# Hybrid mLSTM and block-attention layer with squared-ReLU MLP

A Trainium2 kernel in raw Bass, and a series of changes to it. Each change is traced through the code, then its result is given.

The sync engine loads weight tiles into four `raw` slots, counted by `landed`. For each step the scalar engine copies a piece into the ring `w_hi`, the vector engine writes the remainder into `w_lo`, and the tensor engine multiplies high and low parts in three products; `hi_made` and `lo_made` each count one per step, and so does `w_used`, except in `last_pair`. In the MLP, for each of two halves `f`, eight up blocks alternate between PSUM banks 4, 5 and 6, 7; the scalar engine reads them with `Relu` (`up_read`) and squares them (`up_squared`), and the vector engine transposes the squares into features. The down projection then runs 16 pairs for each of two column halves `n`: ten pairs take two steps, and the six in `SEVEN` take four steps with seven block products built from sums in `w_diff` and `raw`, counted by `diff_made`.

## The inputs

The reference program's inputs, by name, type and shape:

~~~text
x: float32 [1, 256, 2048]
norm_mix: float32 [1, 2048]
w_in: float32 [1, 2048, 10248]
b_if: float32 [1, 8]
norm_h_mlstm: float32 [1, 1024]
norm_q_moba: float32 [1, 128]
norm_k_moba: float32 [1, 128]
w_branch_a: float32 [1, 1024, 2048]
w_branch_b: float32 [1, 1024, 2048]
w_out: float32 [1, 2048, 2048]
norm_mlp: float32 [1, 2048]
w_up: float32 [1, 2048, 8192]
w_down: float32 [1, 8192, 2048]
~~~

## The kernel

This version passes the check below. Parts that the changes do not touch are left out, as marked.

~~~python
from contextlib import ExitStack
import concourse.bass as bass
from concourse import mybir
P = 128
S, D, FF = 256, 2048, 8192
M = S // P
NA, DK, DV = 4, 128, 256
NB, DH = 8, 128
L = 128
CAP = 15.0
EPS = 1e-6
N = 512
KT = D // P
KL = 4
KH = 2
RAW = 4
RING = 4
IF = 2 * NA
IF_COL = 2 * NA * DK + 2 * NA * DV
B_COL = IF_COL + IF
G_COL = B_COL + 3 * NB * DH
W_IN_COLS = [B_COL + N, IF_COL] + [B_COL + N * i for i in range(2, 6)] + [N * i for i in range(6)]
GATES = 1
NW = N + IF
N_WIN = len(W_IN_COLS)
NN = D // N
B_BRANCH = N_WIN
B_OUT = B_BRANCH + 3 * NN
LEAD = 3
B_UP = B_OUT + NN
SEVEN = (3, 5, 7, 9, 11, 13)
ORDER = ((0, 1, 2, 4, 3, 6, 5, 8, 7, 10, 9, 12, 11, 13, 14, 15), (0, 3, 1, 5, 2, 7, 4, 9, 6, 11, 8, 13, 10, 12, 14, 15))
PARTS = [[4 if i in SEVEN else 2 for i in ORDER[n]] for n in range(2)]
DOWN = sum(PARTS[0]) + sum(PARTS[1])
FB = 8 + DOWN // 8
OWN, SHARED = (4, 0), (0, 4)
MASKED = 30000.0
FAR = 1.0e30
F32 = mybir.dt.float32
F32R = mybir.dt.float32r
I32 = mybir.dt.int32
ALU = mybir.AluOpType
ACT = mybir.ActivationFunctionType
AX = mybir.AxisListType.X
QK_BLOCKS = [0, 1, 2, 3, 6, 7]
H_IF_ROWS, H_IF_COLS = 36, 48
H_IF = 43
B_SPREAD = 8
PAIRS = (46, 55, 83, 97)
def p_moba(h):
    return PAIRS[h // 2] + 4 * (h % 2)
def p_mlstm(h):
    return 87 + 6 * h
def p_sv(h):
    return 115 + 3 * h
H_QK = (65, 75, 79, 84)
H_HA = 133
FIRST = 6
FIRST_BANK = (4, 2, 5, 6, 7, 2)
VW = DV + 2
OA = NA * VW
def build(nc, x, norm_mix, w_in, b_if, norm_h, norm_q, norm_k, w_a, w_b, w_out, norm_mlp, w_up, w_down, out):
# ... lines 63 to 70 left out
    with ExitStack() as ctx:
        def sb(name, shape, dt=F32):
            return ctx.enter_context(nc.sbuf_tensor(name, shape, dt))
        def sem(name):
            return ctx.enter_context(nc.semaphore(name))
        def two_widths(name, slots, tiles, dt=F32):
            flat = sb(name, [P, slots * tiles * NW], dt)
            return (flat[:, slots * tiles * (NW - n):].rearrange("p (s t n) -> p s t n", s=slots, t=tiles) for n in (N, NW))
# ... lines 79 to 82 left out
        with nc.sbuf_tensor("ahead", [P, 4 * 384 + 2 * S], F32) as ahead:
            pass
        branch = sb("branch", [P, 16, 2, S], F32R)
        with nc.sbuf_tensor("attn", [P, 8192], F32) as attn:
# ... lines 87 to 93 left out
        with nc.sbuf_tensor("rows_r", [P, M, OA + NA * DV], F32R) as rows_r:
# ... lines 95 to 99 left out
        with nc.sbuf_tensor("sums_a", [P, 2, 3, 2, P], F32R) as sums_a, nc.sbuf_tensor("sums", [P, 4, P], F32) as sums:
# ... lines 101 to 103 left out
        with nc.sbuf_tensor("gate_r", [P, 2 * M * N], F32R) as gate_r:
# ... lines 105 to 122 left out
        with nc.sbuf_tensor("sums_b", [P, 4, 3, 2, P], F32R) as sums_b:
# ... lines 124 to 138 left out
        G_MIX, G_MLP, G_H, G_Q, G_K = 0, 16, 32, 40, 41
# ... lines 140 to 142 left out
        g_dram = nc.dram_tensor("g_rows_dram", (NA, S), F32).ap()
# ... lines 144 to 167 left out
        ps = ctx.enter_context(nc.psum_tensor("ps", [P, 8, 512], F32))
        def banks(a, b):
            return ps[:, a:b, :].rearrange("p b c -> p (b c)")
# ... lines 171 to 203 left out
        def gate_blk(n, a):
            return B_BRANCH + (2 * n + a if n < LEAD else 8 + a)
        def mix_blk(n):
            return B_BRANCH + (6 + n if n < 2 else 8 + n)
        def g_of(h):
            return g_all[h // 2][:, S * (h % 2):S * (h % 2) + S]
        def step_of(f, n, at, part=0):
            return 8 * (B_UP + FB * f + 8) + (sum(PARTS[0]) if n else 0) + sum(PARTS[n][:at]) + part
        def place_of(f, s):
            n = 0 if s < sum(PARTS[0]) else 1
            s -= n * sum(PARTS[0])
            at = 0
            while s >= PARTS[n][at]:
                s -= PARTS[n][at]
                at += 1
            return n, at, s
        def last_shared(n):
            return max(at for at in range(16) if PARTS[n][at] == 4)
        def sum_ops(i):
            q = SEVEN.index(i)
            return sums_a[:, q, :, :, :] if q < 2 else sums_b[:, q - 2, :, :, :]
        def diffs_before(f, n, at):
            return 2 * (len(SEVEN) * (2 * f + n) + sum(x == 4 for x in PARTS[n][:at]))
        def gate_kept(n):
            return 7 + n if n < LEAD else 12
        def gated(n):
            return 10 + n if n < 2 else 11 + n
        @block.sync
        def _(sp):
            def load(blk, k, src):
                if not isinstance(blk, int) or blk >= 1:
                    ahead = 2 if isinstance(blk, int) and blk == GATES + 1 and k < RAW - 1 else 0
                    sp.wait_ge(lo_made, 8 * blk - 8 + 2 * k + 2 + ahead)
                    if not isinstance(blk, int):
                        sp.sem_inc(slot_clear, 1)
                dst = raw_wide[:, k, :, :] if isinstance(blk, int) and blk == GATES else raw[:, k, :, :]
                sp.dma_start(dst, src).then_inc(landed[k], 16)
            first = slice(W_IN_COLS[0], W_IN_COLS[0] + N)
            for t in range(FIRST):
# ... lines 243 to 247 left out
                sp.dma_start(raw[:, t // KL, t % KL, :], w_in_t[:, t, first])\
                  .then_inc(landed[0] if t == KL - 1 else w_tile[t], 16)
            for k in range(FIRST // 2, 8):
                c = slice(2 * P * k, 2 * P * k + 2 * P)
                if k > FIRST // 2:
                    sp.dma_start(rows[:, :, c], x_t[:, :, c]).then_inc(x_landed[k], 16)
                if k == 3:
                    sp.dma_start(raw[:, 1, KH:KL, :], w_in_t[:, 6:8, first]).then_inc(landed[1], 16)
                if k == 4:
                    sp.dma_start(raw[:, 2, 0:KH, :], w_in_t[:, 8:10, first]).then_inc(fifth_landed, 16)
                if k == 5:
                    sp.dma_start(raw[:, 2, KH:KL, :], w_in_t[:, 10:12, first]).then_inc(landed[2], 16)
                if k == 7:
                    load(0, k // 2, w_in_t[:, KL * (k // 2):KL * (k // 2) + KL, first])
# ... lines 262 to 278 left out
            def gate_loads(n):
                for g in range(2):
                    for k in range(4):
                        load(gate_blk(n, g), k, w_in_t[:, KL * k:KL * k + KL, G_COL + D * g + N * n:G_COL + D * g + N * n + N])
            def mix_loads(n):
                for k in range(4):
                    w = w_b_t if k < 2 else w_a_t
                    load(mix_blk(n), k, w[:, KL * (k % 2):KL * (k % 2) + KL, N * n:N * n + N])
# ... lines 287 to 298 left out
            for f in range(2):
# ... lines 300 to 302 left out
                for n in range(2):
                    for at, i in enumerate(ORDER[n]):
                        k = at % RAW
                        if n == 0 and at < RAW:
                            sp.wait_ge(lo_made, 8 * (B_UP + FB * f + 7) + 2 * k + 2)
                        else:
                            was = (n, at - RAW) if at >= RAW else (0, 16 + at - RAW)
                            sp.wait_ge(lo_made, step_of(f, *was) + PARTS[was[0]][was[1]])
                        sp.dma_start(raw[:, k, :, :].rearrange("p (a b) n -> p a (b n)", b=2),
                                     w_down_t[:, 32 * f + 2 * i:32 * f + 2 * i + 2, 2 * N * n:2 * N * n + 2 * N])\
                          .then_inc(landed[k], 16)
            for m in range(M):
                sp.wait_ge(down_read, 5 + m)
# ... lines 316 to 323 left out
            def link(ins):
                steps[0] += 1
                ins.then_inc(pool_step, 1)
                pool.wait_ge(pool_step, steps[0])
# ... lines 328 to 344 left out
            def inverse_rms(out_ap, sum_ap, count, done):
                link(pool.tensor_scalar(sum_ap, sum_ap, 1.0 / count, EPS, ALU.mult, ALU.add))
                w = sum_ap.shape[-1]
                pool.tensor_tensor(out_ap, sum_ap, half_pow[:, 0:w], ALU.pow).then_inc(done, 1)
# ... lines 349 to 363 left out
        def _(act):
            act.dma_start(mix_rows[:, :], norm_mix[0].rearrange("(t p) -> t p", p=P)).then_inc(mix_landed, 16)
            def split_hi(blk, k):
                if isinstance(blk, int) and 8 * blk + k == 4:
                    act.wait_ge(fifth_landed, 16)
                else:
                    act.wait_ge(landed[k // 2], 16 * (blk if blk < B_UP + FB else blk - DOWN // 8 + 8) + 16)
                if not isinstance(blk, int) or 8 * blk + k >= RING:
                    ahead = 1 if isinstance(blk, int) and blk == GATES + 1 and k < RING - 1 else 0
                    act.wait_ge(w_used, 8 * blk + k - RING + 1 + ahead)
                wide = isinstance(blk, int) and blk == GATES
                src, dst = (raw_wide, hi_wide) if wide else (raw, w_hi)
                act.activation(dst[:, k % RING, :, :], src[:, k // 2, KH * (k % 2):KH * (k % 2) + KH, :],
                               ACT.Copy).then_inc(hi_made, 1)
            def keep_rows(g, dst, func=ACT.Copy):
                act.wait_ge(w_used, 8 * g + 8)
                for m in range(M):
                    if g == GATES:
# ... lines 382 to 386 left out
            def keep_vb(g):
                act.wait_ge(w_used, 8 * g + 8)
                c = slice(N * (g - 4), N * (g - 4) + N)
                act.activation(v0_hi[:, c], ps[:, 2 * (g % 2), :], ACT.Copy, scale=rstd[:, 0:1])
                act.activation(vb[:, 1, c], ps[:, 2 * (g % 2) + 1, :], ACT.Copy,
                               scale=rstd[:, 1:2]).then_inc(vb_hi, 1)
            def keep_va(g):
                act.wait_ge(w_used, 8 * g + 8)
                h = 2 * (g - 8)
                for m in range(M):
                    last = act.activation(va[:, m, h:h + 2, 0:DV],
                                          ps[:, 2 * (g % 2) + m, :].rearrange("p (h c) -> p h c", c=DV), ACT.Copy,
                                          scale=rstd[:, m:m + 1])
                last.then_inc(va_hi, 1)
# ... lines 401 to 412 left out
            def exps_moba(h):
                act.wait_ge(low_made, h + 1)
                act.activation(prob[:, h % 4, 0:128], prob[:, h % 4, 0:128], ACT.Exp, scale=-1.0,
                               bias=low[:, h % 2, 0:1], accum_out=psum_p[:, h % 2, 0:1])
                act.activation(prob[:, h % 4, 128:384], prob[:, h % 4, 128:384], ACT.Exp, scale=-1.0,
                               bias=low[:, h % 2, 1:2], accum_out=psum_p[:, h % 2, 1:2]).then_inc(p_made, 1)
            def exps_mlstm(h):
                act.wait_ge(arg_made, h + 1)
                e = e_t[:, h % 2, :]
                diag = e.rearrange("p (b c) -> p b c", c=128)[:, 0:3:2, :]
                act.activation(diag, diag, ACT.Exp, scale=-1.0)
                act.activation(e[:, 128:256], g_of(h)[:, 128:256], ACT.Exp, scale=-1.0,
                               bias=cols[:, 2, h:h + 1]).then_inc(e_made, 1)
# ... lines 426 to 524 left out
            def merged_hi(n):
                act.wait_ge(mg_turned, n + 1)
                for i in range(2):
                    act.activation(merged[:, 4 * n + 2 * i:4 * n + 2 * i + 2, 0, :],
                                   ps[:, 4 + i, :].rearrange("p (t c) -> p t c", t=2), ACT.Copy).then_inc(mg_hi, 1)
# ... lines 530 to 579 left out
            def down_hi(f, s):
# ... lines 581 to 588 left out
                if part == 0:
                    act.wait_ge(landed[k], 16 * (B_UP + 16 * f + 8 + 4 * n + at // RAW) + 16)
                elif part >= 2:
                    act.wait_ge(diff_made, diffs_before(f, n, at) + part - 1)
                act.wait_ge(w_used, g - RING + 1)
                act.activation(dst[:, 0:src.shape[-1]], src, ACT.Copy).then_inc(hi_made, 1)
            def up_jobs(f, i):
                blk0, j = B_UP + FB * f, (i - 12) // 8
                u, at = j % 2, (i - 12) % 8
                feat = (branch, merged)[j // 4 % 2]
                if j < 8 and at == 0:
                    act.wait_ge(w_used, 8 * (blk0 + j) + 8)
                    if j == 0:
                        act.wait_ge(x2_scaled, 1)
                        if f == 1:
                            act.wait_ge(shared_read, 2)
                    for m in range(M):
                        last = act.activation(up_pos[:, N * m:N * m + N], ps[:, 4 + 2 * u + m, :], ACT.Relu,
                                              scale=x2_r[:, m:m + 1])
                    last.then_inc(up_read, 1)
                if j < 8 and at == 1:
                    act.wait_ge(up_read, 8 * f + j + 1)
                    act.activation(up_sq, up_pos, ACT.Square).then_inc(up_squared, 1)
                if j < 8 and at == 6:
                    act.wait_ge(up_turned, 8 * f + j + 1)
                    act.activation(feat[:, 4 * (j % 4):4 * (j % 4) + 4, 0, :],
                                   banks(2 * u, 2 * u + 2).rearrange("p (t c) -> p t c", t=4), ACT.Copy).then_inc(up_hi, 1)
                if at == 0 and 2 * j - 1 in SEVEN:
                    q, t = SEVEN.index(2 * j - 1), 4 * j - 2
                    act.wait_ge(pair_sum, len(SEVEN) * f + q + 1)
                    act.activation((branch, merged)[t // 16][:, t % 16, 0, P:S], sums[:, 0, :], ACT.Copy)
                    act.activation(sum_ops(2 * j - 1)[:, :, 0, :], sums[:, 1:4, :], ACT.Copy).then_inc(pair_hi, 1)
            for f in range(2):
                blk0 = B_UP + FB * f
                for i in range(12, 64 + DOWN + (12 if f == 0 else 0)):
# ... lines 624 to 630 left out
                    for n in range(2):
                        if 8 * blk0 + i == step_of(f, n, last_shared(n), 3) + 3:
                            act.wait_ge(w_used, step_of(f, n, last_shared(n), 3) + 1)
                            act.activation(part_sums[:, 0, :], ps[:, SHARED[n], :], ACT.Copy).then_inc(first_kept, 1)
        @block.vector
        def _(dve):
            steps = [0]
            def link(ins):
                steps[0] += 1
                ins.then_inc(dve_step, 1)
                dve.wait_ge(dve_step, steps[0])
            def split_lo(blk, k):
                dve.wait_ge(hi_made, 8 * blk + k + 1)
                wide = isinstance(blk, int) and blk == GATES
                src, hi, lo = (raw_wide, hi_wide, lo_wide) if wide else (raw, w_hi, w_lo)
                dve.tensor_tensor(lo[:, k % RING, :, :], src[:, k // 2, KH * (k % 2):KH * (k % 2) + KH, :],
                                  hi[:, k % RING, :, :].bitcast(F32), ALU.subtract).then_inc(lo_made, 1)
            def turned_lo(dst, tiles, b0, gain):
                for i, t in enumerate(tiles):
                    last = dve.scalar_tensor_tensor(
                        out=dst[:, t, 1, :], in0=ps[:, b0 + i // 2, S * (i % 2):S * (i % 2) + S],
                        scalar=g_col[:, gain + i:gain + i + 1], in1=dst[:, t, 0, :].bitcast(F32),
                        op0=ALU.mult, op1=ALU.subtract)
                return last
# ... lines 655 to 670 left out
            def if_rows():
                lo, hi = slice(0, L), slice(L, 2 * L)
                link(dve.scalar_tensor_tensor(out=lf[:, :], in0=gi[:, 1, :], scalar=0.0, in1=t_l[:, :],
                                              op0=ALU.min, op1=ALU.subtract))
                for c in (lo, hi):
                    link(dve.tensor_tensor_scan(bcum[:, c], ones_r[:, :], lf[:, c], 0.0, ALU.mult, ALU.add))
                link(dve.tensor_tensor(a_r[:, :], gi[:, 0, :], bcum[:, :], ALU.subtract))
            def if_max_rows():
                lo, hi = slice(0, L), slice(L, 2 * L)
                link(dve.tensor_tensor_scan(g_r[:, lo], a_r[:, lo], a_r[:, lo], 0.0, ALU.max, ALU.max))
                link(dve.tensor_scalar(lw_r[:, :], a_r[:, lo], bcum[:, L - 1:L], None, ALU.add))
                link(dve.tensor_tensor(m1[:, :], bcum[:, L - 1:L], g_r[:, L - 1:L], ALU.add))
                link(dve.tensor_tensor_scan(g_r[:, hi], a_r[:, hi], a_r[:, hi], m1[:, 0:1], ALU.max, ALU.max))
                dve.tensor_tensor(m_r[:, :], bcum[:, :], g_r[:, :], ALU.add).then_inc(if_dve, 1)
            def jobs(H):
# ... lines 686 to 769 left out
                for j, p in enumerate(PAIRS):
# ... lines 771 to 777 left out
                    if H == p + 22:
                        dve.wait_ge(pt_hi_made, j + 1)
                        two = slice(2 * (j % 2), 2 * (j % 2) + 2)
                        dve.tensor_tensor(pt_lo[:, two, 0:256], probT[:, two, 0:256], pt_hi.bitcast(F32),
                                          ALU.subtract).then_inc(pt_lo_made, 1)
                    if H == p + 26:
                        dve.wait_ge(hb_hi, j + 1)
                        hb = branch[:, NB + 2 * j:NB + 2 * j + 2, :, :]
                        dve.tensor_tensor(hb[:, :, 1, :], ps[:, 6, :].rearrange("p (h t) -> p h t", h=2),
                                          hb[:, :, 0, :].bitcast(F32), ALU.subtract).then_inc(hb_lo, 1)
                for h in range(NA):
                    e = e_t[:, h % 2, :]
                    if H == p_mlstm(h) + 5:
# ... lines 791 to 794 left out
                        dve.scalar_tensor_tensor(out=e[:, 256:384], in0=g_of(h)[:, 128:256], scalar=cols[:, 1, h:h + 1],
                                                 in1=late[:, :], op0=ALU.subtract, op1=ALU.max).then_inc(arg_made, 1)
                    if H == p_mlstm(h) + 9:
                        dve.wait_ge(e_made, h + 1)
                        dve.wait_ge(st_made, h + 1)
                        dve.tensor_tensor(e, e, ps[:, (7, 5)[h % 2], 0:384], ALU.mult).then_inc(prod_made, 1)
                    if H == p_mlstm(h) + 13:
                        dve.wait_ge(wt_hi, h + 1)
                        dve.tensor_tensor(wt_lo[h], e, wt[:, h, :].bitcast(F32), ALU.subtract).then_inc(wt_made, 1)
                    if H == p_sv(h) + 5:
                        dve.wait_ge(num_kept, h + 1)
                        dve.tensor_copy(den[:, :, h], ps[:, 4:6, DV:DV + 1].rearrange("p m c -> p (m c)"))\
                           .then_inc(den_kept, 1)
                for b in (4, 5):
                    if H == 8 * b + 13:
                        dve.wait_ge(vb_hi, b - 3)
                        dve.scalar_tensor_tensor(
                            out=v0_lo[b - 4], in0=ps[:, 2 * (b % 2), :], scalar=rstd[:, 0:1],
                            in1=v0_hi[:, N * (b - 4):N * (b - 4) + N].bitcast(F32), op0=ALU.mult,
                            op1=ALU.subtract).then_inc(kept[b % 2], 1)
                for b in (8, 9):
                    if H == 8 * b + 13:
# ... lines 817 to 853 left out
            def gated_b(n):
                dve.wait_ge(w_used, 8 * mix_blk(n) + 4)
                dve.wait_ge(kept[1], gate_kept(n))
                g = gates[n]
                for m in range(M):
                    last = dve.tensor_tensor(g[:, 1, m, :], g[:, 1, m, :], ps[:, m, :], ALU.mult)
                last.then_inc(kept[0], 1)
            def gated_a(n):
                dve.wait_ge(w_used, 8 * mix_blk(n) + 8)
                g = gates[n]
                for m in range(M):
# ... lines 865 to 878 left out
            def merged_lo(n):
                for i in range(2):
                    dve.wait_ge(mg_hi, 2 * n + i + 1)
                    mg = merged[:, 4 * n + 2 * i:4 * n + 2 * i + 2, :, :]
                    dve.tensor_tensor(mg[:, :, 1, :], ps[:, 4 + i, :].rearrange("p (t c) -> p t c", t=2),
                                      mg[:, :, 0, :].bitcast(F32), ALU.subtract).then_inc(mg_lo, 1)
            dve.memset(probT[:, 0, 0:P], 0.0).then_inc(zeros_made, 1)
            dve.wait_ge(g_turned, 1)
# ... lines 887 to 891 left out
            for t in range(FIRST):
                dve.wait_ge(xh_made, t + 1)
                dve.scalar_tensor_tensor(out=xT[:, t, 1, :], in0=ps[:, FIRST_BANK[t], 0:S],
                                         scalar=g_col[:, G_MIX + t:G_MIX + t + 1], in1=xT[:, t, 0, :].bitcast(F32),
                                         op0=ALU.mult, op1=ALU.subtract).then_inc(xl_made, 1)
                if t == 1:
                    dve.wait_ge(w_tile[1], 16)
                    dve.tensor_copy(w_hi[:, 0, 1, S:N], raw[:, 0, 1, S:N]).then_inc(right_hi, 1)
                    dve.wait_ge(right_hi, 1)
                dve.wait_ge(hi_made if t % 2 else tile_hi, t // 2 + 1)
                dve.tensor_tensor(w_lo[:, t // 2, t % 2, :], raw[:, t // KL, t % KL, :],
                                  w_hi[:, t // 2, t % 2, :].bitcast(F32), ALU.subtract)\
                   .then_inc(lo_made if t % 2 else tile_lo, 1)
            for k in range(FIRST // 2, 8):
                dve.wait_ge(xh_made, FIRST // 2 + k + 1)
# ... lines 907 to 920 left out
            for H in range(8 * B_OUT + 8, 8 * B_UP + 12):
                for i in range(NN):
                    if H == 8 * (B_OUT + i) + 11:
                        dve.wait_ge(w_used, 8 * (B_OUT + i) + 8)
                        dve.wait_ge(xr_landed, 16)
                        for m in range(M):
                            r = rows[:, m, N * i:N * i + N]
                            last = dve.tensor_tensor(r, r, ps[:, 2 * (i % 2) + m, :], ALU.add)
                        last.then_inc(kept[i % 2], 1)
                    x2 = rows[:, :, N * i:N * i + N]
                    if H == 8 * (B_OUT + i) + 12:
                        dve.wait_ge(kept[i % 2], 15 + i // 2)
                        turn_blocks(banks(4, 6) if i < 3 else banks(0, 2), x2, 0, 8)
                    if H == 8 * (B_OUT + i) + 13:
                        turn_blocks(banks(4, 6) if i < 3 else banks(0, 2), x2, 8, 16, x2_turned)
                    if H == 8 * (B_OUT + i) + 14:
                        dve.wait_ge(x2_hi, i + 1)
                        turned_lo(xT, range(4 * i, 4 * i + 4), 4 if i < 3 else 0, G_MLP + 4 * i).then_inc(x2_lo, 1)
                if H == 8 * B_UP + 8:
                    dve.wait_ge(x2_summed, NN)
                    link(dve.tensor_reduce(x2_ms[:, :], x2_ss[:, :, :], AX, ALU.add))
                    dve.tensor_scalar(x2_ms[:, :], x2_ms[:, :], 1.0 / D, EPS, ALU.mult, ALU.add).then_inc(x2_meaned, 1)
                split_lo(H // 8, H % 8)
            def down_lo(f, s):
                n, at, part = place_of(f, s)
                g, k = step_of(f, n, at, part), at % RAW
                flat = raw[:, k, :, :].rearrange("p t n -> p (t n)")
                quarters = raw[:, k, :, :]
                if PARTS[n][at] == 2:
                    src = flat[:, 1024 * part:1024 * part + 1024]
                else:
                    src = (flat[:, 1024:2048], flat[:, 0:N], w_diff, flat[:, N:N + 1024])[part]
                    diffs = w_diff.rearrange("p (a n) -> p a n", n=N)
                    if part == 0:
                        dve.wait_ge(landed[k], 16 * (B_UP + 16 * f + 8 + 4 * n + at // RAW) + 16)
                        if n == 0:
                            dve.wait_ge(up_squared, 8 * f + 8)
                        before = [step_of(f, n, x, 2) for x in range(at) if PARTS[n][x] == 4]
                        if before or n == 1:
                            dve.wait_ge(lo_made, (before[-1] if before else step_of(f, 0, last_shared(0), 2)) + 1)
                        dve.tensor_tensor(diffs, quarters[:, 1:4:2, :], quarters[:, 0:2, :],
                                          ALU.subtract).then_inc(diff_made, 1)
                    if part == 1:
                        dve.wait_ge(diff_made, diffs_before(f, n, at) + 1)
                        link(dve.tensor_tensor(quarters[:, 1, :], quarters[:, 3, :], diffs[:, 0, :], ALU.subtract))
                    if part == 2:
                        dve.tensor_tensor(quarters[:, 2, :], quarters[:, 2, :], quarters[:, 1, :],
                                          ALU.subtract).then_inc(diff_made, 1)
                w = src.shape[-1]
                hi, lo = (t[:, g % RING, :, :].rearrange("p t n -> p (t n)")[:, 0:w] for t in (w_hi, w_lo))
                dve.wait_ge(hi_made, g + 1)
                dve.tensor_tensor(lo, src, hi.bitcast(F32), ALU.subtract).then_inc(lo_made, 1)
            def up_jobs(f, i):
                j, at = (i - 12) // 8, (i - 12) % 8
                u = j % 2
                feat = (branch, merged)[j // 4 % 2]
                turned = banks(2 * u, 2 * u + 2)
                squared = up_sq.rearrange("p (m n) -> p m n", m=M)
                if j < 8 and 2 <= at < 6:
                    if at == 2:
                        dve.wait_ge(up_squared, 8 * f + j + 1)
                    turn_blocks(turned, squared, 4 * at - 8, 4 * at - 4, up_turned if at == 5 else None)
                if j < 8 and at == 6:
                    dve.wait_ge(up_hi, 8 * f + j + 1)
                    ft = feat[:, 4 * (j % 4):4 * (j % 4) + 4, :, :]
                    dve.tensor_tensor(ft[:, :, 1, :], turned.rearrange("p (t c) -> p t c", t=4),
                                      ft[:, :, 0, :].bitcast(F32), ALU.subtract).then_inc(up_lo_made, 1)
                if at == 7 and 2 * j + 1 in SEVEN:
                    a11, a21, a12, a22 = (ps[:, 2 * u + 1, P * c:P * c + P] for c in range(4))
                    link(dve.tensor_copy(sums[:, 3, :], a21))
                    dve.tensor_tensor(sums[:, 2, :], a11, sums[:, 3, :], ALU.subtract)
                    link(dve.tensor_tensor(sums[:, 0, :], sums[:, 3, :], a22, ALU.add))
                    link(dve.tensor_tensor(sums[:, 1, :], sums[:, 0, :], a11, ALU.subtract))
                    dve.tensor_tensor(sums[:, 3, :], a12, sums[:, 1, :], ALU.subtract).then_inc(pair_sum, 1)
                if at == 1 and 2 * j - 1 in SEVEN:
                    q, t = SEVEN.index(2 * j - 1), 4 * j - 2
                    dve.wait_ge(pair_hi, len(SEVEN) * f + q + 1)
                    a, ops = (branch, merged)[t // 16][:, t % 16, :, P:S], sum_ops(2 * j - 1)
                    dve.tensor_tensor(a[:, 1, :], sums[:, 0, :], a[:, 0, :].bitcast(F32), ALU.subtract)
                    dve.tensor_tensor(ops[:, :, 1, :], sums[:, 1:4, :], ops[:, :, 0, :].bitcast(F32),
                                      ALU.subtract).then_inc(pair_lo, 1)
            def out_rows(m, n):
                return rows[:, m, 2 * N * n:2 * N * n + 2 * N]
# ... lines 1004 to 1016 left out
            def add_own(f, n):
                dve.wait_ge(w_used, step_of(f, n, 15, 1) + 1)
                for m in range(M):
                    r, b = out_rows(m, n), OWN[n] + 2 * m
                    dve.tensor_tensor(r, r, banks(b, b + 2), ALU.add).then_inc(down_read, 1)
            def add_last():
                r0, r1 = out_rows(0, 1), out_rows(1, 1)
                dve.wait_ge(w_used, step_of(1, 1, 14, 1) + 1)
                link(dve.tensor_tensor(r1[:, N:2 * N], r1[:, N:2 * N], ps[:, OWN[1] + 3, :], ALU.add))
                for i, r in enumerate((r0[:, 0:N], r0[:, N:2 * N], r1[:, 0:N])):
                    dve.wait_ge(bank_done, i + 1)
                    dve.tensor_tensor(r, r, ps[:, OWN[1] + i, :], ALU.add).then_inc(down_read, 1)
                for c in range(2):
                    dve.wait_ge(bank_done, 4 + c)
                    r = r1[:, N + S * c:N + S * c + S]
                    dve.tensor_tensor(r, r, ps[:, SHARED[1] + c, 0:S], ALU.add).then_inc(down_read, 1)
            for f in range(2):
                blk0 = B_UP + FB * f
                for i in range(12, 64 + DOWN + (12 if f == 0 else 0)):
                    up_jobs(f, i)
                    if i < 64:
                        split_lo(blk0 + i // 8, i % 8)
                    elif i < 64 + DOWN:
                        down_lo(f, i - 64)
                    else:
                        split_lo(blk0 + FB + (i - 64 - DOWN) // 8, i % 8)
                    for n in range(2):
                        end = step_of(f, n, last_shared(n), 3)
                        if 8 * blk0 + i in (end + 3, end + 4):
                            add_shared(f, n, 8 * blk0 + i == end + 4)
                        if 8 * blk0 + i == step_of(f, n, 15, 1) + 3:
                            add_own(f, n)
            add_last()
        @block.tensor
        def _(pe):
            def half_rows(blk, k, b0, feat, t0, start=False, stop=False, first_done=None, stop_m=None):
                pe.wait_ge(lo_made, 8 * blk + k + 1)
                for m in range(M):
                    for i in range(KH):
                        t, s = t0 + i, k % RING
                        hi = feat[:, t, 0, P * m:P * m + P]
                        lo = feat[:, t, 1, P * m:P * m + P]
                        first, end = start and i == 0, (stop or m == stop_m) and i == KH - 1
                        o = ps[:, b0 + m, :] if isinstance(b0, int) else \
                            ps[:, bass.ds(b0 + m, 1), :].rearrange("p a c -> p (a c)")
                        pe.matmul(o, hi, w_hi[:, s, i, :], start=first, stop=False)
                        pe.matmul(o, hi, w_lo[:, s, i, :], start=False, stop=False)
                        last = pe.matmul(o, lo, w_hi[:, s, i, :], start=False, stop=end)
                    if m == 0 and first_done is not None:
                        last.then_inc(first_done, 1)
                last.then_inc(w_used, 1)
            def three(bank, a_hi, a_lo, w_at, start, end, cols=slice(0, N), out=slice(0, N)):
                s, c = w_at
                pe.matmul(ps[:, bank, out], a_hi, w_hi[:, s, c, cols], start=start, stop=False)
                pe.matmul(ps[:, bank, out], a_hi, w_lo[:, s, c, cols], start=False, stop=False)
                return pe.matmul(ps[:, bank, out], a_lo, w_hi[:, s, c, cols], start=False, stop=end)
            def feature(t, m):
                return (branch, merged)[t // 16][:, t % 16, :, P * m:P * m + P]
            def whole_pair(f, n, at):
                i = ORDER[n][at]
                for part in range(2):
                    g = step_of(f, n, at, part)
                    pe.wait_ge(lo_made, g + 1)
                    for m in range(M):
                        if n == 0 and at == 0 and part == 0:
                            pe.wait_ge(up_read, 8 * f + 7 + m)
                        a = feature(2 * i + part, m)
                        for c in range(2):
                            last = three(OWN[n] + 2 * m + c, a[:, 0, :], a[:, 1, :], (g % RING, c), at == 0 and part == 0,
                                         at == 15 and part == 1 or (f, n, at, part, m, c) == (1, 1, 14, 1, 1, 1))
                    last.then_inc(w_used, 1)
            def seven_pair(f, n, at):
                i = ORDER[n][at]
                own, shared = OWN[n], SHARED[n]
                first, end = PARTS[n][:at].count(4) == 0, at == last_shared(n)
                a11, a21, a12, a22 = (feature(2 * i + t, m) for t in range(2) for m in range(M))
                s1, ops = a21, sum_ops(i)
                s2, s3, s4 = (ops[:, c, :, :] for c in range(3))
                g = step_of(f, n, at)
                pe.wait_ge(lo_made, g + 1)
                three(own, a12[:, 0, :], a12[:, 1, :], (g % RING, 0), False, False)
                three(own + 1, s4[:, 0, :], s4[:, 1, :], (g % RING, 1), False, False).then_inc(w_used, 1)
                g += 1
                pe.wait_ge(lo_made, g + 1)
                if first and n == 0:
                    pe.wait_ge(up_lo_made, 8 * f + 8)
                elif first:
                    pe.wait_ge(down_read, 4 * f + 2)
                three(shared, a11[:, 0, :], a11[:, 1, :], (g % RING, 0), first, end).then_inc(w_used, 1)
                g += 1
                pe.wait_ge(lo_made, g + 1)
                three(shared + 1, s1[:, 0, :], s1[:, 1, :], (g % RING, 0), first, end)
                three(shared + 3, s3[:, 0, :], s3[:, 1, :], (g % RING, 1), first, end).then_inc(w_used, 1)
                g += 1
                pe.wait_ge(lo_made, g + 1)
                three(shared + 2, s2[:, 0, :], s2[:, 1, :], (g % RING, 0), first, end)
                three(own + 2, a22[:, 0, :], a22[:, 1, :], (g % RING, 1), False, False).then_inc(w_used, 1)
            def last_pair():
                i, g = ORDER[1][15], step_of(1, 1, 15)
                pe.wait_ge(lo_made, g + 2)
                for m, c in ((0, 0), (0, 1), (1, 0)):
                    for part in range(2):
# ... lines 1119 to 1128 left out
            def gate_rows(k):
                pe.wait_ge(lo_made, 8 * GATES + k + 1)
                cols_of = (slice(0, IF + S), slice(IF + S, NW))
                for m in range(M):
                    for i in range(KH):
# ... lines 1134 to 1140 left out
                        for o, c in zip(out_of, cols_of):
                            last = pe.matmul(o, lo, hi_wide[:, s, i, c], start=False, stop=t == KT - 1)
                last.then_inc(w_used, 1)
            def turn(dst_bank, col, src):
                r, c = src.shape
                return pe.transpose(ps[0:c, dst_bank, col:col + r], src, ident[0:r, 0:r])
            def turn_rows(b0, tiles, src, done):
                for i, t in enumerate(tiles):
                    for m in range(M):
                        last = turn(b0 + i // 2, S * (i % 2) + P * m, src[:, m, P * t:P * t + P])
                last.then_inc(done, 1)
            def turn_x(k):
                pe.wait_ge(x_landed[k], 16)
                pe.wait_ge(xl_made, {3: 1, 4: 3, 5: 4, 6: 5, 7: 7}[k])
                turn_rows(4 + (k + 1) % 4, (2 * k, 2 * k + 1), rows, x_turned)
            def turn_tile(t):
                pe.wait_ge(x_tile[t], 16)
                if t == 5:
                    pe.wait_ge(xl_made, 2)
                for m in range(M):
                    last = turn(FIRST_BANK[t], P * m, rows[:, m, P * t:P * t + P])
                last.then_inc(x_turned, 1)
            def tile_rows(t):
                def product(part, w, first):
                    for m in range(M):
                        done = pe.matmul(ps[:, m, :], xT[:, t, part, P * m:P * m + P], w[:, t // 2, t % 2, :],
                                         start=first, stop=False)
                    return done
# ... lines 1169 to 1174 left out
                product(1, w_hi, False)
                pe.wait_ge(lo_made if t % 2 else tile_lo, t // 2 + 1)
                return product(0, w_lo, False)
            def step_rows(k):
                def product(part, w, last):
                    for i in range(KH):
                        for m in range(M):
                            done = pe.matmul(ps[:, m, :], xT[:, 2 * k + i, part, P * m:P * m + P],
                                             w[:, k % RING, i, :], start=False, stop=last and i == KH - 1)
                    return done
# ... lines 1185 to 1188 left out
                product(1, w_hi, False)
                pe.wait_ge(lo_made, k + 1)
                return product(0, w_lo, k == 7)
            def beside(p):
# ... lines 1193 to 1245 left out
            def keep_warm(n):
                for _ in range(n):
                    pe.matmul(ps[:, 0, 0:P], probT[:, 0, 0:P], probT[:, 0, 0:P], start=True, stop=True)
# ... lines 1249 to 1256 left out
            for b in range(N_WIN):
# ... lines 1258 to 1263 left out
                for k in range(8):
                    if b == 0 and 2 * k < FIRST:
                        for t in (2 * k, 2 * k + 1):
# ... lines 1267 to 1269 left out
                            if t + 2 < FIRST:
                                turn_tile(t + 2)
                        last.then_inc(w_used, 1)
                        if k == 2:
                            turn_x(4)
                    elif b == 0:
                        step_rows(k).then_inc(w_used, 1)
                        if k < 6:
                            turn_x(k + 2)
# ... lines 1279 to 1287 left out
            def gate_rows_of(n):
                for a in range(2):
                    pe.wait_ge(kept[a], gate_kept(n) - 1)
                    for k in range(8):
                        half_rows(gate_blk(n, a), k, 2 * a, xT, 2 * k, start=k == 0, stop=k == 7)
                        beside(8 * gate_blk(n, a) + k)
# ... lines 1294 to 1305 left out
            gate_rows_of(3)
            mix_rows_of(2)
            mix_rows_of(3)
            for i in range(NN):
                pe.wait_ge(kept[i % 2], 14 + i // 2)
                for k in range(8):
                    if i == 0:
                        pe.wait_ge(mg_lo, k + 1)
                    half_rows(B_OUT + i, k, 2 * (i % 2), merged, 2 * k, start=k == 0, stop=k == 7)
            for f in range(2):
                blk0 = B_UP + FB * f
                for j in range(8):
                    if j >= 2:
                        pe.wait_ge(up_read, 8 * f + j - 1)
                    elif f == 1:
                        pe.wait_ge(shared_read, 2)
                    for k in range(8):
                        if f == 0 and j == 0 and k in (0, 6):
                            pe.wait_ge(x2_lo, 3 + k // 6)
                        half_rows(blk0 + j, k, 4 + 2 * (j % 2), xT, 2 * k, start=k == 0, stop=k == 7)
                for n in range(2):
                    if n == 1:
                        pe.wait_ge(shared_read, 2 * f + 1)
                    for at, i in enumerate(ORDER[n]):
                        if n == 0:
                            pe.wait_ge(up_lo_made, 8 * f + i // 2 + 1)
                        if i in SEVEN:
                            if n == 0:
                                pe.wait_ge(pair_lo, len(SEVEN) * f + SEVEN.index(i) + 1)
                            seven_pair(f, n, at)
                        elif (f, n, at) == (1, 1, 15):
                            last_pair()
                        else:
                            whole_pair(f, n, at)
_INS = ['x', 'norm_mix', 'w_in', 'b_if', 'norm_h_mlstm', 'norm_q_moba', 'norm_k_moba', 'w_branch_a', 'w_branch_b',
        'w_out', 'norm_mlp', 'w_up', 'w_down']
_OUTS = [((1, S, D), 'float32')]
def kernel(**inputs):
    import numpy as _np
    import concourse.bacc as _bacc
    from concourse import mybir as _mybir
    from concourse.bass_utils import run_bass_kernel_spmd as _run
    nc = _bacc.Bacc("TRN2", target_bir_lowering=False, num_devices=1)
    arrays, args = {}, []
    for name in _INS:
        a = _np.ascontiguousarray(inputs[name])
        arrays[f"in_{name}_dram"] = a
        args.append(nc.dram_tensor(f"in_{name}_dram", a.shape, _mybir.dt.from_np(a.dtype), kind="ExternalInput").ap())
    for i, (shape, dtype) in enumerate(_OUTS):
        dt = _mybir.dt.from_np(_np.dtype(dtype))
        args.append(nc.dram_tensor(f"out_{i}_dram", shape, dt, kind="ExternalOutput").ap())
# ... lines 1357 to 1361 left out
~~~

## The check

Each version is built for the chip and then run in the instruction-level simulator with its race detector on. The run must end, and the outputs must be finite and agree with the reference within bounds. A version can fail by a data race (a PSUM bank conflict among them), a semaphore race, a deadlock, NaN or inf, wrong values, a read of memory that it has not written, or a refusal by the build. The simulator fills memory that was never written with NaN and refuses most reads of bytes that still belong to an earlier tile.

## Change 1, to the kernel above

~~~diff
--- before.py
+++ after.py
@@ -29,7 +29,7 @@
 LEAD = 3
 B_UP = B_OUT + NN
 SEVEN = (3, 5, 7, 9, 11, 13)
-ORDER = ((0, 1, 2, 4, 3, 6, 5, 8, 7, 10, 9, 12, 11, 13, 14, 15), (0, 3, 1, 5, 2, 7, 4, 9, 6, 11, 8, 13, 10, 12, 14, 15))
+ORDER = ((0, 1, 2, 4, 6, 3, 5, 8, 7, 10, 9, 11, 12, 13, 14, 15), (0, 3, 1, 5, 2, 7, 4, 9, 6, 11, 8, 13, 10, 12, 14, 15))
 PARTS = [[4 if i in SEVEN else 2 for i in ORDER[n]] for n in range(2)]
 DOWN = sum(PARTS[0]) + sum(PARTS[1])
 FB = 8 + DOWN // 8
@@ -945,31 +945,33 @@
                 n, at, part = place_of(f, s)
                 g, k = step_of(f, n, at, part), at % RAW
                 flat = raw[:, k, :, :].rearrange("p t n -> p (t n)")
-                quarters = raw[:, k, :, :]
                 if PARTS[n][at] == 2:
                     src = flat[:, 1024 * part:1024 * part + 1024]
                 else:
                     src = (flat[:, 1024:2048], flat[:, 0:N], w_diff, flat[:, N:N + 1024])[part]
-                    diffs = w_diff.rearrange("p (a n) -> p a n", n=N)
-                    if part == 0:
-                        dve.wait_ge(landed[k], 16 * (B_UP + 16 * f + 8 + 4 * n + at // RAW) + 16)
-                        if n == 0:
-                            dve.wait_ge(up_squared, 8 * f + 8)
-                        before = [step_of(f, n, x, 2) for x in range(at) if PARTS[n][x] == 4]
-                        if before or n == 1:
-                            dve.wait_ge(lo_made, (before[-1] if before else step_of(f, 0, last_shared(0), 2)) + 1)
-                        dve.tensor_tensor(diffs, quarters[:, 1:4:2, :], quarters[:, 0:2, :],
-                                          ALU.subtract).then_inc(diff_made, 1)
-                    if part == 1:
-                        dve.wait_ge(diff_made, diffs_before(f, n, at) + 1)
-                        link(dve.tensor_tensor(quarters[:, 1, :], quarters[:, 3, :], diffs[:, 0, :], ALU.subtract))
-                    if part == 2:
-                        dve.tensor_tensor(quarters[:, 2, :], quarters[:, 2, :], quarters[:, 1, :],
-                                          ALU.subtract).then_inc(diff_made, 1)
                 w = src.shape[-1]
                 hi, lo = (t[:, g % RING, :, :].rearrange("p t n -> p (t n)")[:, 0:w] for t in (w_hi, w_lo))
                 dve.wait_ge(hi_made, g + 1)
                 dve.tensor_tensor(lo, src, hi.bitcast(F32), ALU.subtract).then_inc(lo_made, 1)
+                if PARTS[n][at] == 4 and part == 1:
+                    quarters = raw[:, k, :, :]
+                    dve.wait_ge(lo_made, g)
+                    dve.tensor_tensor(quarters[:, 2, :], quarters[:, 2, :], quarters[:, 1, :],
+                                      ALU.subtract).then_inc(diff_made, 1)
+            def first_sums(f, n, at):
+                quarters = raw[:, at % RAW, :, :]
+                diffs = w_diff.rearrange("p (a n) -> p a n", n=N)
+                before = [step_of(f, n, x, 2) for x in range(at) if PARTS[n][x] == 4]
+                dve.wait_ge(landed[at % RAW], 16 * (B_UP + 16 * f + 8 + 4 * n + at // RAW) + 16)
+                if before:
+                    dve.wait_ge(lo_made, before[-1] + 1)
+                elif n == 1:
+                    dve.wait_ge(lo_made, step_of(f, 0, last_shared(0), 2) + 1)
+                else:
+                    dve.wait_ge(up_squared, 8 * f + 8)
+                dve.tensor_tensor(diffs, quarters[:, 1:4:2, :], quarters[:, 0:2, :], ALU.subtract).then_inc(diff_made, 1)
+                dve.wait_ge(diff_made, diffs_before(f, n, at) + 1)
+                link(dve.tensor_tensor(quarters[:, 1, :], quarters[:, 3, :], diffs[:, 0, :], ALU.subtract))
             def up_jobs(f, i):
                 j, at = (i - 12) // 8, (i - 12) % 8
                 u = j % 2
@@ -1037,6 +1039,9 @@
                     if i < 64:
                         split_lo(blk0 + i // 8, i % 8)
                     elif i < 64 + DOWN:
+                        n, at, part = place_of(f, i - 64)
+                        if part == PARTS[n][at] - 1 and at < 15 and PARTS[n][at + 1] == 4:
+                            first_sums(f, n, at + 1)
                         down_lo(f, i - 64)
                     else:
                         split_lo(blk0 + FB + (i - 64 - DOWN) // 8, i % 8)
@@ -1078,13 +1083,23 @@
                     g = step_of(f, n, at, part)
                     pe.wait_ge(lo_made, g + 1)
                     for m in range(M):
-                        if n == 0 and at == 0 and part == 0:
-                            pe.wait_ge(up_read, 8 * f + 7 + m)
                         a = feature(2 * i + part, m)
                         for c in range(2):
                             last = three(OWN[n] + 2 * m + c, a[:, 0, :], a[:, 1, :], (g % RING, c), at == 0 and part == 0,
                                          at == 15 and part == 1 or (f, n, at, part, m, c) == (1, 1, 14, 1, 1, 1))
                     last.then_inc(w_used, 1)
+            def first_pair(f):
+                i, g = ORDER[0][0], step_of(f, 0, 0)
+                pe.wait_ge(up_lo_made, 8 * f + i // 2 + 1)
+                for m in range(M):
+                    pe.wait_ge(up_read, 8 * f + 7 + m)
+                    for part in range(2):
+                        pe.wait_ge(lo_made, g + part + 1)
+                        a = feature(2 * i + part, m)
+                        for c in range(2):
+                            last = three(OWN[0] + 2 * m + c, a[:, 0, :], a[:, 1, :], ((g + part) % RING, c), part == 0, False)
+                        if m == M - 1:
+                            last.then_inc(w_used, 1)
             def seven_pair(f, n, at):
                 i = ORDER[n][at]
                 own, shared = OWN[n], SHARED[n]
~~~

This reorders `ORDER[0]`, moves the sums of four-part pairs into `first_sums` one step ahead, drops the `up_read` wait from `whole_pair`, and defines `first_pair`. Two things are to be checked: whether the first `start` matmuls into banks 4 to 7 come after the scalar engine's `up_read` reads of them, and whether `w_diff` is rewritten only after its previous readers finish, adjacent four-part pairs included.

In the up phase, block 7 of `f = 0` fills banks 6 and 7. Its `Relu` stands at `i = 68` of the scalar loop and waits for `w_used` 288, the count that block 7 completes. `first_pair` holds the `up_read` waits, but no line calls it; `whole_pair(0, 0, 0)` runs without them. It waits for `up_lo_made` 1, which is block 0, and for `lo_made` 289.

The vector engine makes that step at `i = 64`. Its wait for `up_squared` 7 at `i = 62` covers block 6 in banks 4 and 5, but its wait for 8 comes only at `i = 70`. The printed waits of `down_hi` for step 288 name `landed` and `w_used` 285. Nothing orders the `m = 1` matmul into bank 6 against the `Relu` reading bank 6, a collision by the Trainium skill's PSUM page.

For `w_diff`, pairs 3 and 5 are now adjacent at positions 5 and 6. `first_sums` waits for `before[-1] + 1`, the part 2 subtraction, which itself waited for the scalar copy. That place holds; bank 6 races.

Verdict: it fails with a data race.

Result: the version failed with a data race.

~~~text
PsumBankConflict: PSUM bank conflict (core 0): Activation READ(ps) and the earlier PE WRITE(ps) both use PSUM bank 6, partitions 0-31, and nothing orders them: the earlier instruction is PE instruction #3692 and engine Activation is only synchronized with PE instructions through #3685. Two engines may not access one 2048-byte PSUM bank within the same 32-partition quadrant at the same time, reads included and whether or not their bytes overlap (here partitions 0-127 on PE and 0-127 on Activation): the bank is one single-ported RAM per partition and the hardware does not arbitrate. On trn2 the NEFF runs to completion and NRT reports TRAINIUM_NC_ERROR_TYPE_PSUM_COLLISION (NRT_EXEC_COMPLETED_WITH_ERR, code 1004), a colliding read can return corrupted data and a colliding Activation or DVE write is mostly dropped; measured for every pairing of a PE write, an Activation read or write and a DVE read or write in one block, clean across quadrants and across banks. Order the two with a semaphore wait, or put them on different banks. (neuron-cc's scheduler fences such pairs, in a pass concourse does not run; Tile serializes the accesses to each PSUM bank.)
[cut]
~~~

## Change 2, to the kernel above

This one passes the check and is taken as given; a later change starts from it.

~~~diff
--- before.py
+++ after.py
@@ -1085,6 +1085,18 @@
                             last = three(OWN[n] + 2 * m + c, a[:, 0, :], a[:, 1, :], (g % RING, c), at == 0 and part == 0,
                                          at == 15 and part == 1 or (f, n, at, part, m, c) == (1, 1, 14, 1, 1, 1))
                     last.then_inc(w_used, 1)
+            def first_pair(f):
+                i, g = ORDER[0][0], step_of(f, 0, 0)
+                pe.wait_ge(up_lo_made, 8 * f + i // 2 + 1)
+                for m in range(M):
+                    pe.wait_ge(up_read, 8 * f + 7 + m)
+                    for part in range(2):
+                        pe.wait_ge(lo_made, g + part + 1)
+                        a = feature(2 * i + part, m)
+                        for c in range(2):
+                            last = three(OWN[0] + 2 * m + c, a[:, 0, :], a[:, 1, :], ((g + part) % RING, c), part == 0, False)
+                        if m == M - 1:
+                            last.then_inc(w_used, 1)
             def seven_pair(f, n, at):
                 i = ORDER[n][at]
                 own, shared = OWN[n], SHARED[n]
~~~

## Change 3, on top of change 2

~~~diff
--- before.py
+++ after.py
@@ -945,31 +945,33 @@
                 n, at, part = place_of(f, s)
                 g, k = step_of(f, n, at, part), at % RAW
                 flat = raw[:, k, :, :].rearrange("p t n -> p (t n)")
-                quarters = raw[:, k, :, :]
                 if PARTS[n][at] == 2:
                     src = flat[:, 1024 * part:1024 * part + 1024]
                 else:
                     src = (flat[:, 1024:2048], flat[:, 0:N], w_diff, flat[:, N:N + 1024])[part]
-                    diffs = w_diff.rearrange("p (a n) -> p a n", n=N)
-                    if part == 0:
-                        dve.wait_ge(landed[k], 16 * (B_UP + 16 * f + 8 + 4 * n + at // RAW) + 16)
-                        if n == 0:
-                            dve.wait_ge(up_squared, 8 * f + 8)
-                        before = [step_of(f, n, x, 2) for x in range(at) if PARTS[n][x] == 4]
-                        if before or n == 1:
-                            dve.wait_ge(lo_made, (before[-1] if before else step_of(f, 0, last_shared(0), 2)) + 1)
-                        dve.tensor_tensor(diffs, quarters[:, 1:4:2, :], quarters[:, 0:2, :],
-                                          ALU.subtract).then_inc(diff_made, 1)
-                    if part == 1:
-                        dve.wait_ge(diff_made, diffs_before(f, n, at) + 1)
-                        link(dve.tensor_tensor(quarters[:, 1, :], quarters[:, 3, :], diffs[:, 0, :], ALU.subtract))
-                    if part == 2:
-                        dve.tensor_tensor(quarters[:, 2, :], quarters[:, 2, :], quarters[:, 1, :],
-                                          ALU.subtract).then_inc(diff_made, 1)
                 w = src.shape[-1]
                 hi, lo = (t[:, g % RING, :, :].rearrange("p t n -> p (t n)")[:, 0:w] for t in (w_hi, w_lo))
                 dve.wait_ge(hi_made, g + 1)
                 dve.tensor_tensor(lo, src, hi.bitcast(F32), ALU.subtract).then_inc(lo_made, 1)
+                if PARTS[n][at] == 4 and part == 1:
+                    quarters = raw[:, k, :, :]
+                    dve.wait_ge(lo_made, g)
+                    dve.tensor_tensor(quarters[:, 2, :], quarters[:, 2, :], quarters[:, 1, :],
+                                      ALU.subtract).then_inc(diff_made, 1)
+            def first_sums(f, n, at):
+                quarters = raw[:, at % RAW, :, :]
+                diffs = w_diff.rearrange("p (a n) -> p a n", n=N)
+                before = [step_of(f, n, x, 2) for x in range(at) if PARTS[n][x] == 4]
+                dve.wait_ge(landed[at % RAW], 16 * (B_UP + 16 * f + 8 + 4 * n + at // RAW) + 16)
+                if before:
+                    dve.wait_ge(lo_made, before[-1] + 1)
+                elif n == 1:
+                    dve.wait_ge(lo_made, step_of(f, 0, last_shared(0), 2) + 1)
+                else:
+                    dve.wait_ge(up_squared, 8 * f + 8)
+                dve.tensor_tensor(diffs, quarters[:, 1:4:2, :], quarters[:, 0:2, :], ALU.subtract).then_inc(diff_made, 1)
+                dve.wait_ge(diff_made, diffs_before(f, n, at) + 1)
+                link(dve.tensor_tensor(quarters[:, 1, :], quarters[:, 3, :], diffs[:, 0, :], ALU.subtract))
             def up_jobs(f, i):
                 j, at = (i - 12) // 8, (i - 12) % 8
                 u = j % 2
@@ -1037,6 +1039,9 @@
                     if i < 64:
                         split_lo(blk0 + i // 8, i % 8)
                     elif i < 64 + DOWN:
+                        n, at, part = place_of(f, i - 64)
+                        if part == PARTS[n][at] - 1 and at < 15 and PARTS[n][at + 1] == 4:
+                            first_sums(f, n, at + 1)
                         down_lo(f, i - 64)
                     else:
                         split_lo(blk0 + FB + (i - 64 - DOWN) // 8, i % 8)
@@ -1336,9 +1341,13 @@
                             pe.wait_ge(x2_lo, 3 + k // 6)
                         half_rows(blk0 + j, k, 4 + 2 * (j % 2), xT, 2 * k, start=k == 0, stop=k == 7)
                 for n in range(2):
-                    if n == 1:
+                    if n == 0:
+                        first_pair(f)
+                    else:
                         pe.wait_ge(shared_read, 2 * f + 1)
                     for at, i in enumerate(ORDER[n]):
+                        if n == 0 and at == 0:
+                            continue
                         if n == 0:
                             pe.wait_ge(up_lo_made, 8 * f + i // 2 + 1)
                         if i in SEVEN:
~~~

This moves the sums of four-part pairs into `first_sums`, run one step ahead, and has the tensor engine issue the first down pair through `first_pair`. Two things are to be checked: whether `first_sums` and the moved subtraction change `w_diff` and `raw` only after earlier readers finish, and whether `first_pair` keeps `start`, `up_read`, `lo_made` and `w_used` in step with the other engines.

The first `first_sums` of `n = 0` waits for `up_squared`, and the first of `n = 1` for part 2 of the last four-part pair of `n = 0`. In `f = 1` that `up_squared` count, 16, follows `w_used` 440 and so `lo_made` 440, past every step of `f = 0`. Every other one waits for `before[-1] + 1`: that part 2 subtraction read `w_diff` and had waited for `hi_made`, so both readers are done, also for adjacent positions 12 and 13. `link` closes the rewrite of quarter 1. At part 1, `dve.wait_ge(lo_made, g)` covers part 0, the last reader of the old quarter 2. `diff_made` rises twice per pair, and `down_hi` waits for one before part 2 and two before part 3.

`first_pair` waits for `up_read` `8 * f + 7` before banks 4 and 5 and for one more before banks 6 and 7. Each bank gets `start` once, and `continue` skips position 0. In `f = 0`, `w_used` 289 now needs `lo_made` 290, but the copy of step 289 needs only `w_used` 286, so no circle forms; `w_used` 289 already needed `up_read` 8 in `whole_pair`. Each increment follows the last use of its ring slot, and matmuls complete in program order by the Trainium skill's TensorE page.

Verdict: it passes the check.

Result: the version passed the check.

## Change 4, to the kernel above

~~~diff
--- before.py
+++ after.py
@@ -970,6 +970,25 @@
                 hi, lo = (t[:, g % RING, :, :].rearrange("p t n -> p (t n)")[:, 0:w] for t in (w_hi, w_lo))
                 dve.wait_ge(hi_made, g + 1)
                 dve.tensor_tensor(lo, src, hi.bitcast(F32), ALU.subtract).then_inc(lo_made, 1)
+                if PARTS[n][at] == 4 and part == 1:
+                    quarters = raw[:, k, :, :]
+                    dve.wait_ge(lo_made, g)
+                    dve.tensor_tensor(quarters[:, 2, :], quarters[:, 2, :], quarters[:, 1, :],
+                                      ALU.subtract).then_inc(diff_made, 1)
+            def first_sums(f, n, at):
+                quarters = raw[:, at % RAW, :, :]
+                diffs = w_diff.rearrange("p (a n) -> p a n", n=N)
+                before = [step_of(f, n, x, 2) for x in range(at) if PARTS[n][x] == 4]
+                dve.wait_ge(landed[at % RAW], 16 * (B_UP + 16 * f + 8 + 4 * n + at // RAW) + 16)
+                if before:
+                    dve.wait_ge(lo_made, before[-1] + 1)
+                elif n == 1:
+                    dve.wait_ge(lo_made, step_of(f, 0, last_shared(0), 2) + 1)
+                else:
+                    dve.wait_ge(up_squared, 8 * f + 8)
+                dve.tensor_tensor(diffs, quarters[:, 1:4:2, :], quarters[:, 0:2, :], ALU.subtract).then_inc(diff_made, 1)
+                dve.wait_ge(diff_made, diffs_before(f, n, at) + 1)
+                link(dve.tensor_tensor(quarters[:, 1, :], quarters[:, 3, :], diffs[:, 0, :], ALU.subtract))
             def up_jobs(f, i):
                 j, at = (i - 12) // 8, (i - 12) % 8
                 u = j % 2
~~~

This adds to `down_lo` a subtraction into `quarters[:, 2, :]` after part 1 of a four-part pair, and defines `first_sums`, leaving existing lines in place. Two things are to be checked: whether quarter 2 of `raw` has quarter 1 subtracted exactly once before part 3 reads it, and whether `diff_made` advances per pair by the two that `diffs_before` counts.

The first four-part pair, position 4 of `n = 0`, has steps 296 to 299. At part 1, `i = 73`, the new lines wait for `lo_made` 297, which is part 0, and subtract quarter 1 from quarter 2 in place. The old lines at `part == 2` remain, so at `i = 74` the vector engine reads quarter 2 and subtracts again.

Between the two stands `up_jobs(0, 74)`, whose wait for `up_hi` 8 leads back to `up_turned`, raised at `i = 73` ahead of `down_lo`. The `link` of part 1 also precedes the new subtraction. No wait covers its write, so the second subtraction reads quarter 2 unordered after it: a same-engine race. The values are wrong on a chip too, since quarter 1 is taken away twice.

`diff_made` rises at part 0, part 1 and part 2, three times against the two in `diffs_before`. The scalar engine's part 3 copy can pass on the second, before the last subtraction. That count orders the copy after the first subtraction, so the second subtraction in `down_lo` is still the first access to race. `first_sums` is never called.

Verdict: it fails with a data race.

Result: the version failed with a data race.

~~~text
RaceCondition: Single-core race (core 0)
READ(raw) without proper synchronization with prior op WRITE(raw) which is DVE instruction #1040, but this READ is only synchronized with DVE instructions through #1038.
Prior Instruction I-4213 : DVE TensorTensor wait:S[lo_made]>=297 out=[dt.float32@raw_set+1152:[[8320, 128], [1, 512]]] in=[dt.float32@raw_set+1152:[[8320, 128], [1, 512]], dt.float32@raw_set+640:[[8320, 128], [1, 512]]] op=AluOpType.subtract  update:S[diff_made]++1
Current Instruction I-4216 : DVE TensorTensor out=[dt.float32@raw_set+1152:[[8320, 128], [1, 512]]] in=[dt.float32@raw_set+1152:[[8320, 128], [1, 512]], dt.float32@raw_set+640:[[8320, 128], [1, 512]]] op=AluOpType.subtract  update:S[diff_made]++1
~~~
